# A change to a kernel

A Trainium2 kernel in raw Bass. Each change is traced through the code before it is run; then its result is given, and at the end why.

## The inputs

From the reference program:

~~~python
D_MODEL = 1024
BATCH = 1
SEQ = 256
DEPTH = 2
N_MIXERS = 4
D_FF = 2816
NORM_EPS = 1e-6
GN_EPS = 1e-5
ROPE_THETA = 10000.0
Q_BLOCK = 128
NEG_INF = -1e30
A_HEADS = 16
A_HEAD_DIM = 64
A_PATTERNS = ((128, 1), (512, 4), (2048, 16))
A_GROUPS = len(A_PATTERNS)
A_WIDTH = A_GROUPS * A_HEADS * A_HEAD_DIM
B_HEADS = 16
B_NOPE = 64
B_ROPE = 32
B_QK = B_NOPE + B_ROPE
B_VDIM = 64
B_Q_RANK = 384
B_KV_RANK = 256
C_HEADS = 8
C_KDIM = 128
C_VDIM = 256
C_CHUNK = 128
D_WIDTH = 1024
D_BLOCKS = 4
D_BLOCK = D_WIDTH // D_BLOCKS
D_CONV = 4
LRU_C = 8.0
f32 = jnp.float32
CTX_LEN = 256
GRID_W = 64
MLP_HIDDEN = 4 * D_MODEL
N_MOD = 6
NEG_INF_2 = -1e30
ATTN_HEADS = 16
ATTN_KV_HEADS = 4
ATTN_GROUP = ATTN_HEADS // ATTN_KV_HEADS
HEAD_DIM = D_MODEL // ATTN_HEADS
WINDOW = 128
ATTN_BLOCK = 128
ROPE_BASE = 10000.0
ROPE_AXIS_DIM = HEAD_DIM // 2
ROPE_FREQS = ROPE_AXIS_DIM // 2
GLA_HEADS = 4
GLA_KEY_DIM = D_MODEL // 2
GLA_VAL_DIM = D_MODEL
GLA_DK = GLA_KEY_DIM // GLA_HEADS
def setup_inputs(seed=0):
    out = dict(first_inputs(seed))
    for name, value in second_inputs(seed + 1).items():
        if name != "x":
            out[name + "_2"] = value
    return out
def setup_inputs(seed=0):
    import zlib
    import numpy as np
    out = dict(_drawn_inputs(seed))
    spreads = {}
    factors = {'a_q_gain': 5.801,
     'a_k_gain': 6.342,
     'b_q_a_gain': 6.968,
     'b_kv_a_gain': 3.906,
     'b_q_gain': 7.056,
     'b_k_gain': 6.516,
     'g_pre_mix_2': 5.454,
     'g_post_mix_2': 28.539,
     'g_pre_mlp_2': 23.847,
     'g_post_mlp_2': 31.843,
     'attn_sink_2': 8.0,
     'gla_gate_bias_2': 4.216,
     'gla_g_norm_2': 56.04}
    for name, (base, spread) in spreads.items():
        noise = np.random.default_rng([zlib.crc32(name.encode()), seed]).standard_normal(out[name].shape)
        drawn = base * np.exp(spread * noise) if base else spread * noise
        out[name] = jnp.asarray(drawn.astype(out[name].dtype))
    for name, factor in factors.items():
        out[name] = (out[name] * factor).astype(out[name].dtype)
    return out
~~~

## The kernel

This version passes the check below. Parts that the changes do not touch are left out, as marked.

~~~python
import math
import numpy as np
import concourse.bass as bass
import concourse.mybir as mybir
from concourse.alu_op_type import AluOpType as ALU
F32 = mybir.dt.float32
F32R = mybir.dt.float32r
I32 = mybir.dt.int32
ACT = mybir.ActivationFunctionType
AX = mybir.AxisListType.X
D = 1024
KT = 8
FF = 2816
NEG = -1e30
EPS = 1e-6
# ... lines 16 to 38 left out
    for tb in range(2):
# ... lines 40 to 55 left out
    for tb in range(2):
# ... lines 57 to 69 left out
    for at, half in ((0, 32), (32, 16)):
# ... lines 71 to 81 left out
    def up(self, key):
        assert key not in self.fresh, key
        self.fresh.add(key)
        self.n += self.step
        self.at[key] = self.n
        return self.handle, self.step
    def name(self, key):
        self.at[key] = self.n
class Idle:
    def then_inc(self, handle, step):
        return self
# ... lines 93 to 95 left out
    tensor_reduce = tensor_tensor_reduce = tensor_tensor_scan = copy_predicated = reciprocal = memset = dma_start = any
class Lane:
    def __init__(self, engine, counting):
        self.e, self.counting, self.past = engine, counting, {}
    def wait_ge(self, signal, key):
        if self.counting:
            return
        value = signal.at[key]
        if self.past.get(signal, 0) < value:
            self.past[signal] = value
            self.e.wait_ge(signal.handle, value)
# ... lines 107 to 113 stand in the diff
class Program:
    def __init__(self, nc, A, out):
# ... lines 116 to 118 left out
        self.raws = [Signal(nc.alloc_semaphore(f"raw{i}"), 16) for i in range(NRAW)]
        self.signals = [*s.values(), *self.raws]
# ... lines 121 to 127 stand in the diff
        self.v_step, self.y_dve, self.mod = s["v_step"], s["y_dve"], s["mod"]
        self.ones, self.sq, self.powd, self.mul, self.hl = s["ones"], s["sq"], s["powd"], s["mul"], s["hl"]
# ... lines 130 to 178 left out
        self.rstd = f("rstd", 512)[:]
# ... lines 180 to 185 left out
        self.ONES = f("ONES", 128)[:]
        self.MH = f("MH", 16)[:]
# ... lines 188 to 203 left out
        self.PS = nc.alloc_psum_tensor("PS", [128, 8, 512], F32)
# ... lines 205 to 262 left out
        self.nXF = [v(H, 4096 + 2048 * i, [128, 2048]) for i in range(2)]
# ... lines 264 to 357 left out
    def act_begin(self, n=1, held=0):
        act = self.act
        for i in range(n):
            self.act_begun += 1
            while self.act_split < len(self.parted) and self.parted[self.act_split] < self.act_begun + AHEAD - (held if i + 1 == n else 0):
# ... lines 363 to 368 left out
                act.e.activation(self.WH[q % NW][:, 0:nk * nn], self.raw[j % NRAW][:, 0:nk * nn], ACT.Copy).then_inc(*self.hi.up(j))
                self.act_split += 1
    def dve_begin(self, n=1, held=0):
        dve = self.dve
        for i in range(n):
            self.dve_begun += 1
            while self.dve_split < len(self.parted) and self.parted[self.dve_split] < self.dve_begun + AHEAD - (held if i + 1 == n else 0):
# ... lines 376 to 378 left out
                dve.wait_ge(self.hi, j)
# ... lines 380 to 382 left out
    def pe_bank(self, b):
        for signal, key in self.bank[b]:
            self.pe.wait_ge(signal, key)
    def empties(self, banks, *by):
        for b in banks:
            self.bank[b] = by
    def mm(self, out, l, r, start, stop, skip=False):
        return self.pe.e.matmul(out, l, r, start=start, stop=stop, skip_group_check=skip)
# ... lines 391 to 409 left out
    def pe_linear(self, src, x, b0, T, name, tag="", mid=None):
# ... lines 411 to 414 left out
        for k0 in range(0, nk_all, step):
            nk = min(step, nk_all - k0)
            c, wh, wl = self.pe_chunk(src[k0 * 128:(k0 + nk) * 128, :], nk, nn, tag)
            for b in range(nb):
# ... lines 419 to 421 left out
                for k in range(nk):
                    kt = k0 + k
                    xh, xl, ready = x(kt)
                    pe.wait_ge(self.lo, c)
                    for signal, key in ready:
                        pe.wait_ge(signal, key)
                    if kt == 0:
                        self.pe_bank(b0 + b)
                    o = slice(b * 128, b * 128 + 128)
                    m = self.mm3(out, (wh[:, k, o], wl[:, k, o]), (xh, xl), kt == 0, kt == nk_all - 1)
            m.then_inc(*self.lin.up(c))
            if mid and k0 + 2 * step >= nk_all and k0 + step < nk_all:
                mid()
        self.lin.name(name)
    def pe_tokens(self, src, tag, h, b, at, name, wtag=""):
# ... lines 437 to 439 left out
        for tb in range(2):
            xs = slice(tb * 128, tb * 128 + 128)
            for k in range(KT):
                pe.wait_ge(self.lo, c)
                pe.wait_ge(self.xl, (tag, k))
                if k == 0:
                    self.pe_bank(b)
                m = self.mm3(self.PS[:, b, tb * at:tb * at + nn], (self.XH[h][:, k, xs], self.XL[h][:, k, xs]), (wh[:, k, :], wl[:, k, :]), k == 0, k == KT - 1)
        m.then_inc(*self.lin.up(c))
        self.lin.name(name)
# ... lines 450 to 463 stand in the diff
        for tb in range(2):
            for q in range(2):
                at = 2048 + 1024 * q + 128 * tb
                pe.wait_ge(self.sq, (sq, q))
                pe.wait_ge(self.ones, "ones")
                m = self.mm(self.PS[:, b, 256 + tb:257 + tb], self.TMP[:, at:at + 128], self.ONES[:, 0:1], q == 0, q == 1)
        m.then_inc(*self.summed.up(tag))
    def pe_spread(self, tag, h, b):
        pe = self.pe
        dg = self.std[:, 256 * h:256 * h + 256]
        for tb in range(2):
            o = slice(128 * tb, 128 * tb + 128)
            pe.wait_ge(self.mean, tag)
            self.pe_bank(b)
            pe.wait_ge(self.diag, (tag, tb))
            self.mm(self.PS[:, b, 256 + 128 * tb:384 + 128 * tb], self.ONES, dg[:, o], True, True).then_inc(*self.spread.up((tag, tb)))
    def dve_mean(self, tag, h, ps, summed):
# ... lines 481 to 486 stand in the diff
        pool.wait_ge(self.ones, "ones")
        pool.e.tensor_tensor(T[:, 0:2], T[:, 2:4], self.MH[:, 0:2], ALU.pow).then_inc(*self.powd.up(tag))
    def dve_spread(self, tag, h, b):
        dve, ps, dg, rs = self.dve, self.PS[:, b, 256:512], self.std[:, 256 * h:256 * h + 256], self.rstd[:, 256 * h:256 * h + 256]
        for tb in range(2):
            dve.wait_ge(self.powd, tag)
            dve.wait_ge(self.ld_ident, "ident")
            dve.e.tensor_scalar(dg[:, 128 * tb:128 * tb + 128], self.ident, self.TR[:, 4 * h + tb:4 * h + tb + 1], None, ALU.mult).then_inc(*self.diag.up((tag, tb)))
        dve.wait_ge(self.spread, (tag, 1))
        dve.e.tensor_copy(rs, ps).then_inc(*self.rstd_.up(tag))
    def pool_fold(self, SQ, key):
        pool = self.pool
        pool.e.tensor_tensor(SQ[:, 0:2], SQ[:, 0:2], SQ[:, 2:4], ALU.add).then_inc(*self.p_step.up(("fold", key)))
        pool.wait_ge(self.p_step, ("fold", key))
        pool.e.tensor_tensor(SQ[:, 0], SQ[:, 0], SQ[:, 1], ALU.add).then_inc(*self.sq.up(key))
    def tiles(self, t):
        return t.rearrange("p (k t) -> p k t", k=KT)
    def feed_act(self, tag, q, slot, at, ready, free):
        act, R = self.act, self.R[:, 1]
        for signal, key in ready:
            act.wait_ge(signal, key)
        act.wait_ge(self.col, "all")
        for signal, key in free:
            act.wait_ge(signal, key)
        for k in range(4 * q, 4 * q + 4):
            act.e.activation(self.XH[slot][:, k, :], R[:, k, :], ACT.Copy, scale=self.COL[:, at + k:at + k + 1]).then_inc(*self.xh.up((tag, k)))
    def feed_dve(self, tag, q, slot, at, ready, free):
        dve, R = self.dve, self.R[:, 1]
        for signal, key in ready:
            dve.wait_ge(signal, key)
        dve.wait_ge(self.col, "all")
        for signal, key in free:
            dve.wait_ge(signal, key)
        for k in range(4 * q, 4 * q + 4):
            dve.wait_ge(self.xh, (tag, k))
            dve.e.scalar_tensor_tensor(self.XL[slot][:, k, :], R[:, k, :], self.COL[:, at + k:at + k + 1], self.XH[slot][:, k, :].bitcast(F32), ALU.mult, ALU.subtract).then_inc(*self.xl.up((tag, k)))
    def feed_pool(self, tag, q, ready, free):
        pool, R = self.pool, self.R[:, 1]
        SQ = self.TMP[:, 2048 + 1024 * q:3072 + 1024 * q].rearrange("p (k t) -> p k t", k=4)
        for signal, key in ready:
            pool.wait_ge(signal, key)
        for signal, key in free:
            pool.wait_ge(signal, key)
        pool.e.tensor_tensor(SQ, R[:, 4 * q:4 * q + 4, :], R[:, 4 * q:4 * q + 4, :], ALU.mult).then_inc(*self.p_step.up(("square", tag, q)))
# ... lines 531 to 564 left out
        with self.nc.allow_non_contiguous_dma(reason="256 positions"):
            sp.e.dma_start(self.posi, A["positions"][0].rearrange("(b p) -> p b", p=128)).then_inc(*self.ld_pos.up("pos"))
# ... lines 567 to 573 stand in the diff
    def start_pe(self):
        pe = self.pe
# ... lines 576 to 582 left out
    def residual_pe(self, h):
        for k2 in range(4):
            self.pe_bank(k2)
# ... lines 586 to 589 left out
            self.empties([k2], (self.r_dve if k2 % 2 else self.r_act, (h, k2)))
    def residual_act(self, h):
        act = self.act
        for k2 in (0, 2):
            act.wait_ge(self.turned, ("residual", h, k2))
            act.e.activation(self.R[:, h, 2 * k2:2 * k2 + 2, :].rearrange("p k t -> p (k t)"), self.PS[:, k2, :], ACT.Copy).then_inc(*self.r_act.up((h, k2)))
# ... lines 596 to 617 left out
    def late_act(self):
# ... lines 619 to 621 left out
        act.e.activation(self.sn, self.ang_r, ACT.Sin).then_inc(*self.a_step.up("sin"))
        act.e.activation(self.hs, self.ang_r, ACT.Sin, scale=0.5).then_inc(*self.a_step.up("half"))
        act.wait_ge(self.col, "all")
        act.wait_ge(self.ones, "cond")
        for i in range(2):
            act.e.activation(self.CS[:, :, i], self.COL[:, 221 + 8 * i:229 + 8 * i], ACT.Silu).then_inc(*self.a_step.up(("cond", i)))
    def late_dve(self):
# ... lines 629 to 640 left out
        up = lambda key: self.v_step.up(key)
# ... lines 642 to 665 left out
        dve.wait_ge(self.a_step, "half")
# ... lines 667 to 685 left out
    def swiglu_pe(self, s):
# ... lines 687 to 691 left out
        for g in range(6):
# ... lines 693 to 695 left out
            mid = None
            if g == 0:
                self.pe_cols(tag, 3, tag)
                mid = lambda: self.pe_spread(tag, 1, 3)
            self.pe_linear(win[:, FF + g * 512:FF + g * 512 + nn], x, 4, 256, (tag, "up", g), mid=mid)
# ... lines 701 to 704 left out
        context = s == 3
        H = self.hidden(256, lambda kt: (tag, kt // 4))
        for half in range(2):
            mid = None
            if context and half == 0:
                SQ = self.tiles(self.TMP[:, 2048:4096])
# ... lines 711 to 720 stand in the diff
        return self.TMP[:, 2048 + 1024 * s:2048 + 1024 * s + nb * 256]
    FEEDS = [("dil", 1, 8), ("f2", 0, 24), ("lat", 1, 32), ("grid", None, 0)]
    def swiglu_act(self, s):
        act, tag = self.act, f"f{s}"
        for g in range(6):
# ... lines 726 to 731 left out
            act.e.activation(sg, sg, ACT.Silu).then_inc(*self.silu.up((tag, g)))
# ... lines 733 to 736 left out
            act.e.activation(self.HH[:, g * 1024:g * 1024 + nb * 256], hf, ACT.Copy).then_inc(*self.hh.up((tag, g)))
            if s == 0 and g == 2:
                self.late_act()
        nxt, slot, at = self.FEEDS[s]
        if s == 3:
            act.wait_ge(self.hl, (tag, 5))
# ... lines 743 to 748 stand in the diff
                act.wait_ge(self.res, (tag, half))
                if half == 0:
                    act.wait_ge(self.summed, ("ctx0", 1))
                act.e.activation(self.tiles(self.TMP[:, 2048:4096])[:, 4 * half:4 * half + 4, :], self.R[:, 1, 4 * half:4 * half + 4, :], ACT.Square).then_inc(*self.sq_act.up(("grid", half)))
                if half == 0:
                    self.prenorm_act("ctx0", 0, 0, 0, self.tiles(self.TMP[:, 0:2048]))
    def swiglu_dve(self, s):
        dve, tag, PS = self.dve, f"f{s}", self.PS
        three = lambda t: t.rearrange("p (b t) -> p b t", t=256)
        rs = self.rstd[:, 256:512].unsqueeze(1)
        for g in range(6):
# ... lines 760 to 762 left out
            if g == 0:
                self.dve_mean(tag, 1, PS[:, 3, 256:258], tag)
                self.dve_begin()
                self.dve_spread(tag, 1, 3)
                dve.wait_ge(self.rstd_, tag)
            dve.wait_ge(self.lin, (tag, "gate", g))
            dve.e.tensor_tensor(three(sg), PS[:, 0:nb, 0:256], rs.to_broadcast([128, nb, 256]), ALU.mult).then_inc(*self.gated_.up((tag, g)))
# ... lines 770 to 772 left out
            if g < 2:
                dve.wait_ge(self.summed, tag)
# ... lines 775 to 778 left out
                self.late_dve()
        nxt, slot, at = self.FEEDS[s]
# ... lines 781 to 788 stand in the diff
            elif half == 0:
                self.prenorm_dve("ctx0", 0, 0, 0, self.tiles(self.TMP[:, 0:2048]), [(self.lin, (tag, "up", 5))])
    def swiglu_pool(self, s):
        pool, tag = self.pool, f"f{s}"
        three = lambda t: t.rearrange("p (b t) -> p b t", t=256)
        rs = self.rstd[:, 256:512].unsqueeze(1)
        self.pool_pow(tag, 1)
        for g in range(6):
# ... lines 797 to 799 left out
            pool.wait_ge(self.silu, (tag, g))
            pool.e.tensor_tensor(three(sg), three(sg), rs.to_broadcast([128, nb, 256]), ALU.mult).then_inc(*self.mul.up((tag, g)))
            pool.wait_ge(self.hh, (tag, g))
            pool.e.tensor_tensor(self.HL[:, o], hf, self.HH[:, o].bitcast(F32), ALU.subtract).then_inc(*self.hl.up((tag, g)))
        nxt = self.FEEDS[s][0]
        if s < 3:
            for half in range(2):
                self.feed_pool(nxt, half, [(self.res, (tag, half))], [])
            return
        SQ = self.tiles(self.TMP[:, 2048:4096])
# ... lines 810 to 816 stand in the diff
        return [(self.turned, ("residual", 1, 3)), (self.weighed, ("dil", 3, 7)), (self.lin, ("f1", "out", 1)), (self.weighed, ("lat", 3, 3))][s]
    def x_free(self, tag):
# ... lines 819 to 823 left out
    def squares_act(self, tag, h, SQ, ready):
        act = self.act
        for q in range(2):
# ... lines 827 to 838 stand in the diff
        rs = self.rstd[:, 256 * h:256 * h + 256]
        dve.wait_ge(self.rstd_, tag)
        dve.wait_ge(self.mod, (l, 24 * sub // 4 + 3))
        for signal, key in free:
            dve.wait_ge(signal, key)
        for k in range(KT + 2):
            if k < KT:
                dve.e.scalar_tensor_tensor(XF[:, k, :], self.R[:, h, k, :], gain[:, k:k + 1], rs, ALU.mult, ALU.mult).then_inc(*self.v_step.up(("prenorm", tag, k)))
            if k >= 2:
                j = k - 2
                dve.wait_ge(self.xh, (tag, j))
                dve.e.scalar_tensor_tensor(self.XL[h][:, j, :], XF[:, j, :], bias[:, j:j + 1], self.XH[h][:, j, :].bitcast(F32), ALU.add, ALU.subtract).then_inc(*self.xl.up((tag, j)))
    def modulation_pe(self):
        pe, PS = self.pe, self.PS
        def turn(l, n, b2):
            pe.wait_ge(self.evac, ("mod", l, n))
            self.pe_bank(b2)
            for i in range(4):
                m = self.mm(PS[:, b2, 2 * i:2 * i + 2], self.MR[:, i * 128:i * 128 + 128], self.CST[:, SEL:SEL + 2], True, True)
# ... lines 858 to 860 left out
        before = None
        for l in range(2):
            w = self.A["w_mod_2"][l]
            for n in range(12):
                for k0 in (0, 4):
                    c, wr, _ = self.pe_chunk(w[k0 * 128:k0 * 128 + 512, n * 512:n * 512 + 512], 4, 512, "mod")
                    pe.wait_ge(self.raws[c % NRAW], c)
                    pe.wait_ge(self.a_step, ("cond", 1))
# ... lines 869 to 916 left out
        before = None
# ... lines 918 to 938 left out
    def turn_o_act(self, tag, h):
        act = self.act
        for k2 in range(4):
            act.wait_ge(self.turned, (tag, "o", k2))
            act.e.activation(self.XH[h][:, 2 * k2:2 * k2 + 2, :].rearrange("p k t -> p (k t)"), self.PS[:, k2, :], ACT.Copy).then_inc(*self.xh.up((tag, 2 * k2)))
    def turn_o_dve(self, tag, h):
        dve = self.dve
        for k2 in range(4):
            o = slice(2 * k2, 2 * k2 + 2)
            dve.wait_ge(self.xh, (tag, 2 * k2))
# ... lines 949 to 952 left out
        for half in range(2):
# ... lines 954 to 957 left out
        for half in range(2):
# ... lines 959 to 962 left out
        for half in range(2):
# ... lines 964 to 967 left out
        for half in range(2):
# ... lines 969 to 972 left out
        tb, j = divmod(r, 2)
# ... lines 974 to 979 left out
        pe, PS = self.pe, self.PS
# ... lines 981 to 1083 left out
        act, PS = self.act, self.PS
# ... lines 1085 to 1145 left out
    def dilated_dve(self):
        dve, PS = self.dve, self.PS
        ss, rs = self.small[:, 16:24], self.small[:, 24:32]
# ... lines 1149 to 1226 left out
    def dilated_pool(self):
        pool = self.pool
        ss, rs = self.small[:, 16:24], self.small[:, 24:32]
        XR, QR = [self.TMP[:, 512 * i:512 * i + 512] for i in range(2)], [self.TMP[:, 1024 + 512 * i:1536 + 512 * i] for i in range(2)]
# ... lines 1231 to 1248 left out
                pool.e.tensor_scalar(rs, ss, 1.0 / 64, EPS, ALU.mult, ALU.add).then_inc(*self.p_step.up(key("mean")))
# ... lines 1250 to 1269 left out
        pe, PS = self.pe, self.PS
# ... lines 1271 to 1292 left out
        def up(src, kt0, nk, nn, b0, name):
            c, wh, wl = self.pe_chunk(src, nk, nn)
            for tb in range(2):
                xs = slice(tb * 128, tb * 128 + 128)
                for k in range(nk):
                    pe.wait_ge(self.lo, c)
                    pe.wait_ge(self.xl, ("latc", kt0 + k))
                    if k == 0:
                        self.pe_bank(b0 + tb)
                    m = self.mm3(PS[:, b0 + tb, 0:nn], (self.bCH[:, kt0 + k, xs], self.bCL[:, kt0 + k, xs]), (wh[:, k, :], wl[:, k, :]), k == 0, k == nk - 1)
            m.then_inc(*self.lin.up(c))
            self.lin.name(name)
# ... lines 1305 to 1370 left out
    def latent_act(self):
        act, PS, sm, CQ = self.act, self.PS, self.small, self.bCQ
# ... lines 1373 to 1375 left out
        SQ = [self.bT[0], self.bT3]
# ... lines 1377 to 1386 left out
        before = (self.evac, ("lat", "in", 2))
        for tb in range(2):
# ... lines 1389 to 1392 left out
        for tb in range(2):
# ... lines 1394 to 1456 left out
    def latent_dve(self):
        dve, PS, sm, CQ = self.dve, self.PS, self.small, self.bCQ
        rs, sskr = sm[:, 20:24], sm[:, 24:26]
# ... lines 1460 to 1463 left out
        SQ, XR = [self.bT[0], self.bT3], [four(self.bT[1]), four(self.TMP[:, 2048:2816])]
# ... lines 1465 to 1471 left out
        for tb in range(2):
# ... lines 1473 to 1538 left out
        for hs in range(-1, 4):
# ... lines 1540 to 1557 left out
            dve.e.reciprocal(rd, den).then_inc(*self.v_step.up(("lat", "recip", hs)))
# ... lines 1559 to 1565 left out
    def latent_pool(self):
        pool, sm, CQ = self.pool, self.small, self.bCQ
        ss, rs = sm[:, 16:20], sm[:, 20:24]
        ss8, rs8 = [sm[:, 32:40], sm[:, 128:136]], [sm[:, 40:48], sm[:, 136:144]]
        four = lambda t: t.rearrange("p (b h d) -> p b h d", b=2, h=4)
        XR = [four(self.bT[1]), four(self.TMP[:, 2048:2816])]
        T2 = [four(self.bT2), four(self.TMP[:, 1536:1792])]
        def rstd(ss, rs, n, d, key):
            pool.e.tensor_scalar(rs, ss, 1.0 / d, EPS, ALU.mult, ALU.add).then_inc(*self.p_step.up(("lat", "mean", key)))
            pool.wait_ge(self.p_step, ("lat", "mean", key))
            pool.e.tensor_tensor(rs, rs, self.MH[:, 0:n], ALU.pow).then_inc(*self.norm.up(("lat", *key)))
        self.tokens_pow("lat")
        pool.wait_ge(self.sq_act, ("lat", "c", 1, 1))
# ... lines 1579 to 1634 left out
    def to_y_act(self, key, half, h, p, lin, first, last, free=()):
        act = self.act
        y, SQ = self.y_of(half, h)
        for signal, k in free:
            act.wait_ge(signal, k)
        if first:
            act.wait_ge(self.lin, lin)
            if last:
                act.e.activation(SQ, p, ACT.Square).then_inc(*self.sq_act.up(key))
            act.e.activation(y, p, ACT.Copy).then_inc(*self.y_act.up(key))
        elif last:
            act.wait_ge(self.y_dve, key)
            act.e.activation(SQ, y, ACT.Square).then_inc(*self.sq_act.up(key))
# ... lines 1648 to 1653 left out
    def y_fold_pool(self, key, h):
        self.pool.wait_ge(self.sq_act, key)
        self.pool_fold(self.y_of(0, h)[1], key)
    def gated_dve(self, tag, h, q, l, sub, rms, y):
        dve = self.dve
        Y, g, rs = self.Y[:, h], self.MA[:, l, 2 * sub + 1, :, 1 - h], self.rstd[:, 256 * h:256 * h + 256]
        R = self.R[:, h, 4 * q:4 * q + 4, :]
        dve.wait_ge(self.rstd_, rms)
        dve.wait_ge(*y)
        dve.wait_ge(self.mod, (l, 6 * sub + 5))
        dve.wait_ge(self.summed, (rms, 1))
        for k in range(4 * q, 4 * q + 4):
            t = dve.e.scalar_tensor_tensor(Y[:, k, :], Y[:, k, :], g[:, k:k + 1], rs, ALU.mult, ALU.mult)
# ... lines 1667 to 1669 left out
    def gated_pool(self, tag, h, q, l, sub, rms, y):
        pool = self.pool
        Y4, R = self.Y[:, h, 4 * q:4 * q + 4, :], self.R[:, h, 4 * q:4 * q + 4, :]
        g, rs = self.MA[:, l, 2 * sub + 1, 4 * q:4 * q + 4, 1 - h], self.rstd[:, 256 * h:256 * h + 256]
        pool.wait_ge(self.rstd_, rms)
        pool.wait_ge(*y)
        pool.wait_ge(self.mod, (l, 6 * sub + 5))
        pool.wait_ge(self.summed, (rms, 1))
        pool.e.tensor_tensor(Y4, Y4, rs.unsqueeze(1).to_broadcast([128, 4, 256]), ALU.mult).then_inc(*self.p_step.up((tag, "gate", 1)))
# ... lines 1679 to 1682 left out
    def last_products_pe(self, t, src, xs, tags, first):
        YSQ = [self.tiles(self.TMP[:, 2048 * h:2048 * h + 2048]) for h in range(2)]
        SQ = self.tiles(self.nSQ[0])
        self.pe_linear(src[:, 0:512], xs, 0, 512, (t, "o", 0))
        self.empties(range(4), self.y_made(first, (t, 0, 0)))
        def hooks():
            yield
            yield
            self.pe_sums(t + "y1", 1, 0, YSQ[1], self.sq, (t, 0, 1), 0, True)
            yield
            self.pe_sums(t + "y0", 0, 0, YSQ[0], self.sq, (t, 0, 0), 2, True)
            yield
# ... lines 1695 to 1727 stand in the diff
        pe = self.pe
        blocks = [self.pe_chunk(src[512 * i:512 * i + 512, :], 4, 512) for i in range(2)]
        next(hooks, None)
        for h in (1, 0):
            for b in range(4):
                bank, at = out(h, b)
                for kt in range(KT):
                    c, wh, wl = blocks[kt // 4]
                    xh, xl, ready = xs(kt)
                    pe.wait_ge(self.lo, c)
                    for signal, key in ready:
                        pe.wait_ge(signal, key)
                    if kt == 0:
                        self.pe_bank(bank)
                    o = slice(b * 128, b * 128 + 128)
                    m = self.mm3(self.PS[:, bank, at:at + 256], (wh[:, kt % 4, o], wl[:, kt % 4, o]), (xh[:, h], xl[:, h]), kt == 0, kt == KT - 1)
# ... lines 1744 to 1754 left out
    def last_products_act(self, t, first, l, sub, free):
        self.act_begin(2)
        for h in (1, 0):
# ... lines 1758 to 1774 stand in the diff
        self.dve_begin(2)
        if not first:
            for h in (1, 0):
                self.to_y_dve((t, 0, h), 0, h, self.y_banks(0, h), (t, "o", 0), before(0, h))
# ... lines 1779 to 1811 stand in the diff
            early = (lambda: self.pe_sums(t + "y1", 1, 0, SQ, self.sq, (t, 0, 1), 0, True)) if half else None
# ... lines 1813 to 1835 stand in the diff
    def last_product_dve(self, t, first, l, sub, n_chunks, nxt, before):
        PS = self.PS
        for half in range(2):
# ... lines 1839 to 1858 stand in the diff
        per, nb = 4096 // T, 1024 // T
# ... lines 1860 to 1882 left out
    def mlp_act(self, l):
# ... lines 1884 to 1888 left out
        for grp in range(32 // per):
            for i in range(per // 4):
# ... lines 1891 to 1894 left out
                for j in range(0, 4, nb):
# ... lines 1896 to 1901 left out
                    elif u == 1:
                        act.wait_ge(self.summed, ("glan1", 1) if l else ("gridn0", 1))
# ... lines 1904 to 1907 left out
                    act.e.activation(HH[:, v * 1024:v * 1024 + 1024], hf, ACT.Copy).then_inc(*self.hh.up(("mlp", l, grp, v)))
# ... lines 1909 to 1941 left out
    def mlp_pool(self, l):
# ... lines 1943 to 1949 left out
        for grp in range(32 // per):
            for v in range(4):
# ... lines 1952 to 1960 left out
                pool.wait_ge(self.hh, key)
# ... lines 1962 to 1971 left out
    def grid_pe(self):
        pe, PS, TMP = self.pe, self.PS, self.TMP
# ... lines 1974 to 1976 left out
        tags = ("ctx0", "grid")
        def proj(n, b0):
            c, wh, wl = self.pe_chunk(w_qkv[:, 256 * n:256 * n + 256], 8, 256, "grid")
            for tb in range(4):
                h, o = tb // 2, tb % 2
                xs = slice(o * 128, o * 128 + 128)
                for k in range(KT):
                    pe.wait_ge(self.lo, c)
                    pe.wait_ge(self.xl, (tags[h], k))
                    if k == 0:
                        self.pe_bank(b0 + h)
# ... lines 1988 to 1995 left out
        next(pk), next(pk)
# ... lines 1997 to 2006 stand in the diff
                pass
        for g in range(4):
# ... lines 2009 to 2011 left out
            self.pe_bank(b)
# ... lines 2013 to 2017 left out
        def queries(g):
# ... lines 2019 to 2024 left out
            for pair in range(2):
# ... lines 2026 to 2028 left out
                self.pe_bank(b)
# ... lines 2030 to 2034 left out
        def scores(g, i0):
# ... lines 2036 to 2041 left out
            for j in range(2):
                rows = slice(64 * j, 64 * j + 64)
                self.mm(PS[:, 4 + j, 0:n], self.cQT[g % 2][rows, pair, tb * 128:tb * 128 + 128], self.cKT[rows, g, 0:n], True, True).then_inc(*self.scored.up(("grid", g, i0 + j)))
                self.empties([4 + j], (self.maxed, ("grid", g, i0 + j)))
        def turn_p(g, i):
# ... lines 2047 to 2049 left out
            pe.wait_ge(self.expd, ("grid", g, i))
# ... lines 2051 to 2056 left out
        def pv(g, i):
# ... lines 2058 to 2063 left out
            for k in range(n):
                m = self.mm(PS[:, 7, o * 256 + hd * 64:o * 256 + hd * 64 + 64], self.cPT[i % 2][:, k * 128:k * 128 + 128], self.cV[:, k, g * 64:g * 64 + 64], k == 0, k == n - 1)
# ... lines 2066 to 2070 left out
        nxt = iter(())
        for n in range(34):
            g, p = divmod(n, 8)
            if n < 32:
                if p == 0 and g < 3:
                    nxt = queries(g + 1)
                scores(g, 2 * p)
                next(nxt, None)
# ... lines 2079 to 2088 left out
    def grid_act(self):
        act, PS, TMP = self.act, self.PS, self.TMP
        xr = TMP[:, 0:512]
        qf = [TMP[:, 1024 + 1024 * i:2048 + 1024 * i].rearrange("p (b n) -> p b n", b=4) for i in range(2)]
# ... lines 2093 to 2098 stand in the diff
        act.wait_ge(self.summed, ("grid", 1))
        act.wait_ge(self.xl, ("grid", 7))
# ... lines 2101 to 2131 left out
        def score(g, i):
# ... lines 2133 to 2137 left out
            act.e.activation(self.cSM[u][:, 0:n + 1], self.cSM[u][:, 0:n + 1], ACT.Exp, bias=nm[:, u:u + 1], scale=0.125, accum_out=dens[seg][:, 4 * o + hd:4 * o + hd + 1]).then_inc(*self.expd.up(("grid", g, i)))
# ... lines 2139 to 2148 left out
        nxt = iter(())
        for n in range(34):
            g, p = divmod(n, 8)
            if n < 32:
                if p == 0 and g < 3:
                    nxt = queries(g + 1)
# ... lines 2155 to 2158 left out
            if n < 32:
                score(g, 2 * p + 1)
                next(nxt, None)
# ... lines 2162 to 2164 left out
    def grid_dve(self):
        dve, PS = self.dve, self.PS
        sk8 = self.small[:, 88:104]
        mx, nm = self.small[:, 104:108], self.small[:, 108:112]
# ... lines 2169 to 2176 stand in the diff
            dve.e.tensor_copy(self.cKT[:, g, :], PS[:, 4 + g % 2, :]).then_inc(*self.emptied.up(("grid", "k", g)))
        self.dve_begin()
# ... lines 2179 to 2188 left out
            dve.e.tensor_tensor_reduce(SM[:, 0:n], PS[:, b, 0:n], self.CST[:, 512 * o:512 * o + n], 1.0, col, ALU.add, ALU.max, mx[:, u:u + 1]).then_inc(*self.maxed.up(("grid", g, i)))
            dve.e.tensor_copy(SM[:, n:n + 1], col)
            dve.wait_ge(self.maxed, ("grid", g, i))
            dve.e.tensor_scalar(nm[:, u:u + 1], mx[:, u:u + 1], -0.125, None, ALU.mult).then_inc(*self.v_step.up(("grid", "neg", g, i)))
# ... lines 2193 to 2199 left out
            dve.e.tensor_copy(self.cPT[1][:, 0:n * 128], PS[:, self.bank_of["grid", "p", g, i], 0:n * 128]).then_inc(*self.emptied.up(("grid", "p", g, i)))
        def pv(g, i):
# ... lines 2202 to 2205 left out
            dve.e.reciprocal(rd, dens[seg]).then_inc(*self.v_step.up(("grid", "recip", g, seg)))
# ... lines 2207 to 2229 left out
    def grid_pool(self):
# ... lines 2231 to 2233 left out
        qf = [TMP[:, 1024 + 1024 * i:2048 + 1024 * i].rearrange("p (b n) -> p b n", b=4) for i in range(2)]
        KD = TMP[:, 1024:3072].rearrange("p (b g u d) -> p b g u d", b=4, g=4, u=2)
# ... lines 2236 to 2242 stand in the diff
            if n in (2, 3):
                pool.wait_ge(self.turned, ("grid", "q", n - 2, 1))
# ... lines 2245 to 2253 left out
                pool.e.tensor_tensor(x[:, b], x[:, b], C[:, b].unsqueeze(1).to_broadcast([128, 4, 64]), ALU.mult).then_inc(*self.p_step.up(("grid", "cos", n, b)))
# ... lines 2255 to 2259 left out
    def gla_sp(self):
# ... lines 2261 to 2265 left out
        sp.wait_ge(self.summed, ("mlp0y0", 1))
# ... lines 2267 to 2272 left out
    def gla_pe(self):
        pe, PS = self.pe, self.PS
# ... lines 2275 to 2281 left out
        for k in range(KT):
            xh, xl, _ = self.x_both(("mlp0n1", "mlp0n0"))(k)
# ... lines 2284 to 2302 left out
        def gates(h):
            for z in range(2):
# ... lines 2305 to 2308 left out
                self.mm(PS[:, z, :], self.gUP[:, d, h * 128:h * 128 + 128], self.gD, True, True).then_inc(*self.gla_mm.up(("gates", h, d)))
# ... lines 2310 to 2337 left out
        def chunks(h, d, fill):
# ... lines 2339 to 2343 left out
            for tb in range(2):
                o = slice(tb * 128, tb * 128 + 128)
                self.mm(PS[:, b, o], self.gki[d][:, o], gqd[:, o], True, True).then_inc(*self.scored.up(("gla", h, d, tb)))
# ... lines 2347 to 2411 left out
    def gla_act(self):
        act, PS = self.act, self.PS
# ... lines 2414 to 2419 left out
        act.e.activation(self.GDH, self.gWD.rearrange("p (k e r) -> p k e r", e=2, k=KT), ACT.Copy).then_inc(*self.a_step.up(("gla", "down")))
# ... lines 2421 to 2425 left out
        def gates(h):
            a, g, b, X = self.gla_x(h)
            for d in range(2):
                z = d
                bias = self.COL[:, 213 + 4 * d + h:214 + 4 * d + h]
# ... lines 2431 to 2512 left out
    def gla_dve(self):
        dve, PS = self.dve, self.PS
        lat = lambda v: v[:, 256:512].rearrange("p (c t) -> p c t", t=64)
        rs = self.small[:, 178:180]
# ... lines 2517 to 2525 left out
        def gates(h):
            a, g, b, X = self.gla_x(h)
            for d in range(2):
                z = d
                bias = self.COL[:, 213 + 4 * d + h:214 + 4 * d + h]
# ... lines 2531 to 2610 left out
    def gla_pool(self):
        pool = self.pool
        lat = lambda v: v[:, 256:512].rearrange("p (c t) -> p c t", t=64)
        ss, rs = self.small[:, 176:178], self.small[:, 178:180]
# ... lines 2615 to 2710 left out
~~~

## The check

Each version is built for the chip and then run in the instruction-level simulator with its race detector on. The run must end, and the outputs must be finite and agree with the reference within bounds. A version can fail by a data race, a semaphore race, a deadlock, NaN or inf, wrong values, a read of memory that it has not written, or a refusal by the build. The simulator fills memory that was never written with NaN and refuses most reads of bytes that still belong to an earlier tile.

## Change 1, to the kernel above

~~~diff
--- before.py
+++ after.py
@@ -107,7 +107,7 @@
 LOADS = ["ld_x", "ld_ctx", "ld_rows", "ld_ident", "ld_consts", "ld_gains", "ld_pos", "ld_masks", "ld_gate"]
 SIGNALS = [
     "lin", "turned", "summed", "spread", "scored", "weighed", "modded", "gla_mm",
-    "hi", "r_act", "xh", "hh", "silu", "sq_act", "evac", "expd", "a_step", "y_act",
+    "hi", "r_act", "xh", "hh", "silu", "sq_act", "root", "evac", "expd", "a_step", "y_act",
     "lo", "r_dve", "col", "xl", "mean", "diag", "rstd", "gated", "prod", "res", "maxed", "rotated", "emptied", "o_done", "v_step", "y_dve", "mod",
     "ones", "sq", "powd", "mul", "hl", "p_step", "norm", "res_pool",
 ]
@@ -121,7 +121,7 @@
         self.lin, self.turned, self.summed, self.spread = s["lin"], s["turned"], s["summed"], s["spread"]
         self.scored, self.weighed, self.modded, self.gla_mm = s["scored"], s["weighed"], s["modded"], s["gla_mm"]
         self.hi, self.r_act, self.xh, self.hh, self.silu = s["hi"], s["r_act"], s["xh"], s["hh"], s["silu"]
-        self.sq_act, self.evac, self.expd, self.a_step, self.y_act = s["sq_act"], s["evac"], s["expd"], s["a_step"], s["y_act"]
+        self.sq_act, self.root, self.evac, self.expd, self.a_step, self.y_act = s["sq_act"], s["root"], s["evac"], s["expd"], s["a_step"], s["y_act"]
         self.lo, self.r_dve, self.col, self.xl, self.mean = s["lo"], s["r_dve"], s["col"], s["xl"], s["mean"]
         self.diag, self.rstd_, self.gated_, self.prod, self.res = s["diag"], s["rstd"], s["gated"], s["prod"], s["res"]
         self.maxed, self.rotated, self.emptied, self.o_done = s["maxed"], s["rotated"], s["emptied"], s["o_done"]
@@ -450,14 +450,14 @@
     def pe_sums(self, tag, h, q, SQ, signal, key, b, folded):
         pe = self.pe
         ks = [4 * q] if folded else range(4 * q, 4 * q + 4)
-        for tb in range(2):
-            for k in ks:
-                pe.wait_ge(signal, key)
-                pe.wait_ge(self.ones, "ones")
-                if q == 0:
-                    self.pe_bank(b + tb)
-                m = self.mm(self.PS[:, b + tb, 0:1], SQ[:, k, 128 * tb:128 * tb + 128], self.ONES[:, 0:1], k == 0, q == 1 and k == ks[-1])
+        for k in ks:
+            pe.wait_ge(signal, key)
+            pe.wait_ge(self.ones, "ones")
+            if q == 0:
+                self.pe_bank(b)
+            m = self.mm(self.PS[:, b, 0:256], self.ONES, SQ[:, k, :], k == 0, q == 1 and k == ks[-1])
         m.then_inc(*self.summed.up((tag, q)))
+        self.empties([b], (self.root, tag))
     def pe_cols(self, tag, b, sq):
         pe = self.pe
         self.pe_bank(b)
@@ -481,6 +481,14 @@
         dve, T = self.dve, self.TR[:, 4 * h:4 * h + 4]
         dve.wait_ge(self.summed, summed)
         dve.e.tensor_scalar(T[:, 2:4], ps, 1.0 / D, EPS, ALU.mult, ALU.add).then_inc(*self.mean.up(tag))
+    def act_root(self, tag, h, b):
+        act = self.act
+        act.wait_ge(self.summed, (tag, 1))
+        act.e.activation(self.rstd[:, 256 * h:256 * h + 256], self.PS[:, b, 0:256], ACT.Sqrt, scale=1.0 / D, bias=self.MH[:, 8:9]).then_inc(*self.root.up(tag))
+    def dve_invert(self, tag, h):
+        dve, rs = self.dve, self.rstd[:, 256 * h:256 * h + 256]
+        dve.wait_ge(self.root, tag)
+        dve.e.reciprocal(rs, rs).then_inc(*self.rstd_.up(tag))
     def pool_pow(self, tag, h):
         pool, T = self.pool, self.TR[:, 4 * h:4 * h + 4]
         pool.wait_ge(self.mean, tag)
@@ -567,7 +575,8 @@
     def start_pool(self):
         pool = self.pool
         pool.e.memset(self.ONES, 1.0).then_inc(*self.ones.up("one"))
-        pool.e.memset(self.MH, -0.5).then_inc(*self.ones.up("ones"))
+        pool.e.memset(self.MH[:, 8:16], EPS).then_inc(*self.ones.up("eps"))
+        pool.e.memset(self.MH[:, 0:8], -0.5).then_inc(*self.ones.up("ones"))
         pool.e.memset(self.CS, 0.0).then_inc(*self.ones.up("cond"))
         for q in range(2):
             self.feed_pool("f0", q, [(self.r_act, (1, 2 * q)), (self.r_dve, (1, 2 * q + 1))], [])
@@ -711,10 +720,6 @@
                 mid = lambda: [self.pe_sums("ctx0", 0, q, SQ, self.sq, ("ctx0", q), 5, True) for q in range(2)]
             self.pe_linear(wout[:, half * 512:half * 512 + 512], H, 4 * half, 256, (tag, "out", half), mid=mid)
             self.empties(range(4 * half, 4 * half + 4), (self.res, (tag, half)))
-            if context and half == 0:
-                self.empties([5, 6], (self.mean, "ctx0"))
-                self.pe_spread("ctx0", 0, 5)
-                self.empties([5], (self.rstd_, "ctx0"))
     def sg(self, s, nb):
         return self.TMP[:, 1024 * s:1024 * s + nb * 256]
     def hf(self, s, nb):
@@ -743,6 +748,8 @@
             self.squares_act("ctx0", 0, self.tiles(self.TMP[:, 2048:4096]), [])
         for half in range(2):
             self.act_begin(6)
+            if s == 3 and half == 0:
+                self.act_root("ctx0", 0, 5)
             if s < 3:
                 self.feed_act(nxt, half, slot, at, [(self.res, (tag, half))], self.x_free(nxt))
             else:
@@ -781,8 +788,7 @@
         for half in range(2):
             self.dve_begin(6)
             if s == 3 and half == 0:
-                self.dve_mean("ctx0", 0, PS[:, 5:7, 0], ("ctx0", 1))
-                self.dve_spread("ctx0", 0, 5)
+                self.dve_invert("ctx0", 0)
             self.res_dve(tag, half, 0.5)
             if s < 3:
                 self.feed_dve(nxt, half, slot, at, [(self.res, (tag, half))], self.x_free(nxt))
@@ -810,7 +816,6 @@
         for q in range(2):
             pool.wait_ge(self.sq_act, ("ctx0", q))
             self.pool_fold(SQ[:, 4 * q:4 * q + 4], ("ctx0", q))
-        self.pool_pow("ctx0", 0)
         pool.wait_ge(self.sq_act, ("grid", 0))
         self.pool_fold(SQ[:, 0:4], ("grid", 0))
     def h_free(self, s):
@@ -827,12 +832,14 @@
             for signal, key in ready[q] if ready else ():
                 act.wait_ge(signal, key)
             act.e.activation(SQ[:, 4 * q:4 * q + 4, :], self.R[:, h, 4 * q:4 * q + 4, :], ACT.Square).then_inc(*self.sq_act.up((tag, q)))
-    def prenorm_act(self, tag, h, l, sub, XF):
+    def prenorm_act(self, tag, h, l, sub, XF, mid=None):
         act = self.act
         bias = self.MOD[:, l, 24 * sub:24 * sub + 8, 1 - h]
         for k in range(KT):
             act.wait_ge(self.v_step, ("prenorm", tag, k))
             act.e.activation(self.XH[h][:, k, :], XF[:, k, :], ACT.Identity, bias=bias[:, k:k + 1]).then_inc(*self.xh.up((tag, k)))
+            if mid and k == 1:
+                mid()
     def prenorm_dve(self, tag, h, l, sub, XF, free):
         dve = self.dve
         gain, bias = self.MA[:, l, 2 * sub, :, 1 - h], self.MOD[:, l, 24 * sub:24 * sub + 8, 1 - h]
@@ -1695,33 +1702,21 @@
             self.empties([4, 5], self.y_made(first, (t, 1, 1)))
             yield
             self.pe_sums(t + "y1", 1, 1, YSQ[1], self.sq_act, (t, 1, 1), 0, False)
-            self.empties([0, 1], (self.mean, t + "y1"))
-            yield
-            self.pe_spread(t + "y1", 1, 0)
-            self.empties([0], (self.rstd_, t + "y1"))
+            yield
             yield
         self.pe_halves_of(src[:, 512:1024], xs, tags, lambda h, b: ((4 if h else 6) + b // 2, 256 * (b % 2)), hooks(), (t, "o", 1))
         self.empties([6, 7], self.y_made(first, (t, 1, 0)))
         for q in range(2):
             self.pe_sums(t + "n1", 1, q, YSQ[1], self.sq_act, (t + "n1", q), 4, False)
-        self.empties([4, 5], (self.mean, t + "n1"))
         self.pe_mods.send((1, 6))
-        self.pe_spread(t + "n1", 1, 4)
-        self.empties([4], (self.rstd_, t + "n1"))
         self.pe_sums(t + "y0", 0, 1, YSQ[0], self.sq_act, (t, 1, 0), 2, False)
-        self.empties([2, 3], (self.mean, t + "y0"))
         def rest():
             yield
-            self.pe_spread(t + "y0", 0, 2)
-            self.empties([2], (self.rstd_, t + "y0"))
             yield
             yield
             yield
             for q in range(2):
                 self.pe_sums(t + "n0", 0, q, SQ, self.sq_act, (t + "n0", q), 6, False)
-            self.empties([6, 7], (self.mean, t + "n0"))
-            self.pe_spread(t + "n0", 0, 6)
-            self.empties([6], (self.rstd_, t + "n0"))
             yield
         return rest()
     def pe_halves_of(self, src, xs, tags, out, hooks, name):
@@ -1758,17 +1753,19 @@
             self.to_y_act((t, 0, h), 0, h, self.y_banks(0, h), (t, "o", 0), first, True, free)
         self.act_begin(2, 1)
         self.to_y_act((t, 1, 1), 1, 1, self.y_banks(1, 1), ((t, "o", 1), 1), first, True)
-        self.act.wait_ge(self.summed, (t + "y1", 1))
+        self.act_root(t + "y1", 1, 0)
         self.squares_act(t + "n1", 1, self.tiles(self.TMP[:, 2048:4096]), [[(self.res, (t, 1, q))] for q in range(2)])
         self.to_y_act((t, 1, 0), 1, 0, self.y_banks(1, 0), ((t, "o", 1), 0), first, True)
+        self.act_root(t + "n1", 1, 4)
         self.fill_act(1)
         self.act.wait_ge(self.lin, ((t, "o", 1), 0))
-        self.prenorm_act(t + "n1", 1, *self.next_norm(l, sub), self.tiles(self.nXF[1]))
+        self.prenorm_act(t + "n1", 1, *self.next_norm(l, sub), self.tiles(self.nXF[1]), lambda: self.act_root(t + "y0", 0, 2))
         self.act_settle()
     def next_norm(self, l, sub):
         return (l, 1) if sub == 0 else (l + 1, 0)
     def rest_act(self, t, l, sub):
         self.squares_act(t + "n0", 0, self.tiles(self.nSQ[0]), [[(self.res_pool, (t, 0, 0))], [(self.res, (t, 0, 1))]])
+        self.act_root(t + "n0", 0, 6)
         self.prenorm_act(t + "n0", 0, *self.next_norm(l, sub), self.tiles(self.nXF[0]))
     def last_products_dve(self, t, first, l, sub, before):
         PS = self.PS
@@ -1779,33 +1776,25 @@
         self.dve_begin(2, 1)
         if not first:
             self.to_y_dve((t, 1, 1), 1, 1, self.y_banks(1, 1), ((t, "o", 1), 1), before(1, 1))
-        self.dve_mean(t + "y1", 1, PS[:, 0:2, 0], (t + "y1", 1))
-        self.dve_spread(t + "y1", 1, 0)
+        self.dve_invert(t + "y1", 1)
         for q in range(2):
             self.gated_dve(t, 1, q, l, sub, t + "y1", self.y_made(first, (t, q, 1)))
         if not first:
             self.to_y_dve((t, 1, 0), 1, 0, self.y_banks(1, 0), ((t, "o", 1), 0), before(1, 0))
-        self.dve_mean(t + "n1", 1, PS[:, 4:6, 0], (t + "n1", 1))
         self.dve_mods.send(6)
-        self.dve_spread(t + "n1", 1, 4)
+        self.dve_invert(t + "n1", 1)
         self.prenorm_dve(t + "n1", 1, *self.next_norm(l, sub), self.tiles(self.nXF[1]), [(self.lin, ((t, "o", 1), 0))])
-        self.dve_mean(t + "y0", 0, PS[:, 2:4, 0], (t + "y0", 1))
     def rest_dve(self, t, first, l, sub):
-        self.dve_spread(t + "y0", 0, 2)
+        self.dve_invert(t + "y0", 0)
         self.gated_dve(t, 0, 1, l, sub, t + "y0", self.y_made(first, (t, 1, 0)))
-        self.dve_mean(t + "n0", 0, self.PS[:, 6:8, 0], (t + "n0", 1))
-        self.dve_spread(t + "n0", 0, 6)
+        self.dve_invert(t + "n0", 0)
         self.dve.wait_ge(self.res_pool, (t, 0, 0))
         self.prenorm_dve(t + "n0", 0, *self.next_norm(l, sub), self.tiles(self.nXF[0]), [])
     def last_products_pool(self, t):
         for h in (1, 0):
             self.y_fold_pool((t, 0, h), h)
-        self.pool_pow(t + "y1", 1)
-        self.pool_pow(t + "n1", 1)
-        self.pool_pow(t + "y0", 0)
     def rest_pool(self, t, first, l, sub):
         self.gated_pool(t, 0, 0, l, sub, t + "y0", self.y_made(first, (t, 0, 0)))
-        self.pool_pow(t + "n0", 0)
     def last_product_pe(self, t, src, xs, first, nxt):
         SQ = self.tiles(self.TMP[:, 2048:4096])
         for half in range(2):
@@ -1813,23 +1802,19 @@
             self.pe_linear(src[:, half * 512:half * 512 + 512], xs, 4 * half, 256, (t, "o", half), mid=early)
             self.empties(range(4 * half, 4 * half + 4), self.y_made(first, (t, half, 1)))
         self.pe_sums(t + "y1", 1, 1, SQ, self.sq_act, (t, 1, 1), 0, False)
-        self.empties([0, 1], (self.mean, t + "y1"))
-        self.pe_spread(t + "y1", 1, 0)
-        self.empties([0], (self.rstd_, t + "y1"))
         if nxt:
             self.pe_mods.send((0, 2))
             for q in range(2):
                 self.pe_sums(t + "n1", 1, q, self.tiles(self.nSQ[1]), self.sq_act, (t + "n1", q), 4, False)
-            self.empties([4, 5], (self.mean, t + "n1"))
-            self.pe_spread(t + "n1", 1, 4)
-            self.empties([4], (self.rstd_, t + "n1"))
     def last_product_act(self, t, first, l, sub, n_chunks, nxt, free):
         for half in range(2):
             self.act_begin(n_chunks)
             self.to_y_act((t, half, 1), half, 1, self.PS[:, 4 * half:4 * half + 4, 0:256], (t, "o", half), first, True, free)
+        self.act_root(t + "y1", 1, 0)
         if nxt:
             self.act.wait_ge(self.lin, (t, "o", 1))
             self.squares_act(t + "n1", 1, self.tiles(self.nSQ[1]), [[(self.res, (t, 1, q))] for q in range(2)])
+            self.act_root(t + "n1", 1, 4)
             self.fill_act(0)
             self.act_settle()
             self.prenorm_act(t + "n1", 1, *self.next_norm(l, sub), self.tiles(self.nXF[1]))
@@ -1839,20 +1824,15 @@
             self.dve_begin(n_chunks)
             if not first:
                 self.to_y_dve((t, half, 1), half, 1, PS[:, 4 * half:4 * half + 4, 0:256], (t, "o", half), before(half, 1))
-        self.dve_mean(t + "y1", 1, PS[:, 0:2, 0], (t + "y1", 1))
-        self.dve_spread(t + "y1", 1, 0)
+        self.dve_invert(t + "y1", 1)
         for q in range(2):
             self.gated_dve(t, 1, q, l, sub, t + "y1", self.y_made(first, (t, q, 1)))
         if nxt:
             self.dve_mods.send(2)
-            self.dve_mean(t + "n1", 1, PS[:, 4:6, 0], (t + "n1", 1))
-            self.dve_spread(t + "n1", 1, 4)
+            self.dve_invert(t + "n1", 1)
             self.prenorm_dve(t + "n1", 1, *self.next_norm(l, sub), self.tiles(self.nXF[1]), [(self.lin, (t, "o", 1))])
     def last_product_pool(self, t, nxt):
         self.y_fold_pool((t, 0, 1), 1)
-        self.pool_pow(t + "y1", 1)
-        if nxt:
-            self.pool_pow(t + "n1", 1)
     def mlp_pe(self, l):
         w_in, w_out = self.A["w_mlp_in_2"][l], self.A["w_mlp_out_2"][l]
         T = 256 if l else 512
@@ -1997,10 +1977,7 @@
         SQ = self.tiles(TMP[:, 2048:4096])
         self.pe_sums("grid", 1, 0, SQ, self.sq, ("grid", 0), 4, True)
         self.pe_sums("grid", 1, 1, SQ, self.sq_act, ("grid", 1), 4, False)
-        self.empties([4, 5], (self.mean, "grid"))
         next(pv_)
-        self.pe_spread("grid", 1, 4)
-        self.empties([4], (self.rstd_, "grid"))
         next(pv_)
         for p in (pk, pv_):
             for _ in p:
@@ -2093,6 +2070,7 @@
         KD = TMP[:, 1024:3072].rearrange("p (b g u d) -> p b g u d", b=4, g=4, u=2)
         nm, dens = self.small[:, 108:112], [self.small[:, 160 + 8 * i:168 + 8 * i] for i in range(2)]
         self.act_begin()
+        self.act_root("grid", 1, 4)
         self.prenorm_act("grid", 1, 0, 0, self.tiles(TMP[:, 0:2048]))
         heads = PS[:, 0, :].rearrange("p (b g d) -> p b g d", b=2, g=4)
         act.wait_ge(self.lin, ("grid", "in", 4))
@@ -2169,8 +2147,7 @@
         dens, rd = [self.small[:, 160 + 8 * i:168 + 8 * i] for i in range(2)], self.small[:, 116:124]
         dve.e.tensor_scalar(sk8, self.small[:, 232:248], 8.0, None, ALU.mult).then_inc(*self.v_step.up(("grid", "sink")))
         self.dve_begin()
-        self.dve_mean("grid", 1, PS[:, 4:6, 0], ("grid", 1))
-        self.dve_spread("grid", 1, 4)
+        self.dve_invert("grid", 1)
         self.prenorm_dve("grid", 1, 0, 0, self.tiles(self.TMP[:, 0:2048]), [(self.res, ("f3", 1))])
         for g in range(4):
             dve.wait_ge(self.turned, ("grid", "k", g))
@@ -2236,7 +2213,6 @@
         C = self.CST[:, AX_C:AX_C + 128].rearrange("p (b d) -> p b d", b=2)
         Sn = self.CST[:, AX_S:AX_S + 128].rearrange("p (b d) -> p b d", b=2)
         parts = lambda t: t.rearrange("p h (a u f) -> p h a u f", a=2, u=2)
-        self.pool_pow("grid", 1)
         for n in (4, 0, 1, 2, 3):
             pool.wait_ge(self.evac, ("grid", "in", n, 1))
             pool.wait_ge(self.ld_ident, "ident")
~~~

### Trace

1. Hunks in order.
 - `SIGNALS` and `Program` gain the semaphore `root`, in the list row beside `sq_act` and `evac`.
 - `pe_sums` uses one bank `b`, columns 0:256, with all of `ONES` stationary, and sets `empties([b], (self.root, tag))`.
 - New `act_root` (ACT, PSUM to `rstd`) and `dve_invert` (reciprocal in place).
 - `start_pool` splits the `MH` memset: columns 8:16 hold EPS, 0:8 hold -0.5.
 - swiglu s == 3, PE/ACT/DVE/Pool: ctx0 sums stay in bank 5; mean, pow and spread go.
 - `prenorm_act` gains `mid`, run after k == 1.
 - `last_products_*` and `rest_*`: y1 in bank 0, n1 in 4, y0 in 2, n0 in 6.
 - `last_product_*`: y1 in bank 0, n1 in 4.
 - grid: sums in bank 4, root on ACT, invert on DVE, Pool pow gone.

2. Arithmetic of `pe_sums`. The stationary `ONES` is [128,128] and the moving `SQ[:, k, :]` is [128,256], so every partition of `PS[:, b, 0:256]` gets the sum over the 128 input partitions. Columns 0:256 fp32 are 1 KiB, inside one bank. Unfolded q = 0 runs k = 0..3 with start at k = 0; q = 1 runs k = 4..7 with stop at 7. Folded runs k = 0 or k = 4, where `pool_fold` leaves its result. Mixed y1 (folded q = 0, plain q = 1) starts at 0 and stops at 7. Then sqrt(sum/1024 + EPS) and its reciprocal equal the old pow(-0.5). Values agree.

3. Operand legality. ACT reads PSUM fp32 and writes SBUF fp32. Its bias is a [128,1] SBUF operand, a form the Trainium skill's ScalarE page allows. The same page routes reciprocals to VectorE and keeps Sqrt on ScalarE, which is the split here; the sqrt error it measures is 58 ULP, far below a normalisation's needs. `dve_invert` reads and writes exactly the same range, so there is no partial overlap.

4. Is `MH[:, 8:9]` written before ACT reads it? Pool's memsets raise `ones` in the order one, eps, ones, cond. ACT waits `self.ones, "cond"` in `late_act` during s == 0, before any `act_root`. That closes it. Does any reader of `MH` want -0.5 beyond column 7? Visible readers take 0:2 and 0:n; the paired statistics in sight are 2, 4 or 8 wide (`small[:, 16:24]`, `sm[:, 32:40]`). `tokens_pow` and some pow lines are left out; nothing printed goes past 8.

5. ctx0. ACT issues `squares_act`, `act_begin(6)`, then `act_root`, which waits `summed ("ctx0", 1)`. PE makes those sums in `mid` at the fifth chunk of out-half 0, waiting for Pool's folds of squares ACT has already issued. PE half 1 reaches bank 5 and waits `root ctx0`. Could `act_begin(6)` need half 1 first? The old order already made PE's half 1 wait for DVE's rstd, which came after `dve_begin(6)`, itself waiting `hi` from that same `act_begin(6)`. No new edge leads back. Bank 6 keeps its earlier owner and no sum touches it.

6. `rstd` has a new writer, ACT, while DVE and Pool read it.
 - y1 then n1 on h = 1: `squares_act(n1)` waits both `res (t,1,q)`, raised after the `gated_dve` reads of rs. Closed before `act_root(n1)`.
 - y0 then n0 on h = 0: `squares_act(n0)` waits `res_pool (t,0,0)` and `res (t,0,1)`. Closed.
 - The next y1 or y0 over an old prenorm: `prenorm_act` waited `v_step` for all eight k, each raised by the DVE reader.
 - grid over f3: ACT waited `hl ("f3", 5)`, after Pool's `mul`, and DVE's gated reads feed the silu.
 The reciprocal raises `rstd_`, which every reader waits.

7. Banks in `last_products`. Old `empties([0, 1], ...)` covered bank 1; now bank 1 keeps `y_made(first, (t,0,0))`, set for range(4), and nothing writes it between. `pe_mods.send((1, 6))` appears to take banks 1 and 6, and both owners are completed evacuations. Bank 3 is likewise. Bank 0's `root` owner is set at q = 0, but q = 1 does not call `pe_bank`, so PE does not wait on itself. The yield counts of `hooks` and `rest` are unchanged.

8. Order in `last_products`. PE: n1 sums, mods, y0 sums. ACT: `act_root(y1)`, n1 squares, `to_y_act` (1,0), `act_root(n1)`, `fill_act(1)`, then prenorm with y0's root after k = 1. n1's sums come before the mods on PE, so the n1 root needs nothing from `fill_act(1)`. y0's sums come after the mods, and `fill_act(1)` is issued before that root. DVE supplies `v_step` 0 and 1 after inverting n1, with no y0 dependence. Closed.

9. Order in `last_product` with nxt. PE sends `(0, 2)` to the mods before n1's sums; ACT now waits for n1's sums in `act_root(n1)` before `fill_act(0)`. Is there a cycle? `turn` waits `evac ("mod", l, n)`, an ACT signal, and `fill_act(0)` may raise it. If one send both fills bank 0 and turns that same n, PE waits for ACT and ACT for PE. `before = None` ahead of the loop points to a turn deferred by one n, whose evacuation an earlier fill made; then no cycle follows. Lines 869 to 916 and `fill_act` are left out, so the cycle is not shown.

10. Waits removed with Pool's pows. In grid, Pool later writes `KD` in `TMP[:, 1024:3072]`, overlapping `SQ`, which PE sums read. The old wait on `mean` covered that. Now Pool first waits `evac ("grid", "in", ...)`, which ACT raises after `act.wait_ge(self.summed, ("grid", 1))`. Closed. `gated_pool` still waits `rstd_` and `summed (rms, 1)`. In ctx0, ACT waits `summed ("ctx0", 1)` before overwriting `SQ`, and Pool's grid fold waits `sq_act ("grid", 0)`.

11. Grid PE. Bank 4 is owned by `root grid`, raised by ACT right after `act_begin()`. The projections between sums and prenorm do not wait for it. Bank 5 keeps `res ("f3", 1)`, the reader of swiglu's last output. Every printed `pe_sums` tag (ctx0, grid, y0, y1, n0, n1) has one `act_root` and one `dve_invert`, under the same `nxt` guard, so `fresh` sees no repeated key.

12. Weighing. No certain fault stands. The riskiest new accesses are ACT's writes of `rstd`, closed by the `res` and `res_pool` waits in `squares_act`. The largest remaining doubt is a deadlock from `act_root(n1)` ahead of `fill_act(0)`, which rests on lines left out; a wide `MH` reader is a smaller one. The forecast is a pass, with deadlock the likeliest failure.

Verdict before the run: it passes the check (chance of passing: 64 in 100).

### Result

The version passed the check. It also gave the right result on a Trainium2 chip.

## Why change 1 passed

A near version deadlocked:

~~~text
DeadlockException: Deadlock detected!
simulate(): machine quiescent with 54 timeline(s) still parked — deadlock:
  core 0 I-10418: parked on SemWait { wait: SyncWait { sync_type: semaphore, id: 114, ant_name: Some("root"), wait_mode: sem_ge_imm, wait_value: Some(1), wait_reg: None }, receive_overhead_ns: 29 }
  core 0 I-10435: pa
~~~

From that version to this one:

~~~diff
--- before.py
+++ after.py
@@ -749,4 +749,6 @@
         for half in range(2):
             self.act_begin(6)
+            if s == 3 and half == 0:
+                self.act_root("ctx0", 0, 5)
             if s < 3:
                 self.feed_act(nxt, half, slot, at, [(self.res, (tag, half))], self.x_free(nxt))
@@ -757,5 +759,4 @@
                 act.e.activation(self.tiles(self.TMP[:, 2048:4096])[:, 4 * half:4 * half + 4, :], self.R[:, 1, 4 * half:4 * half + 4, :], ACT.Square).then_inc(*self.sq_act.up(("grid", half)))
                 if half == 0:
-                    self.act_root("ctx0", 0, 5)
                     self.prenorm_act("ctx0", 0, 0, 0, self.tiles(self.TMP[:, 0:2048]))
     def swiglu_dve(self, s):
~~~

The tightest place is the end of `swiglu_dve` for s == 3. There `self.dve_invert("ctx0", 0)` stands before `self.res_dve(tag, half, 0.5)`, so DVE waits for `root` of ctx0 before it can raise `res` of ("f3", 0).

ACT must therefore raise that root before it waits for the same `res`. The line `self.act_root("ctx0", 0, 5)`, placed right after `self.act_begin(6)` and ahead of `act.wait_ge(self.res, (tag, half))`, does this. It needs only `summed` of ("ctx0", 1), which PE makes in half 0's `mid` from squares already issued.

The near version called it after that `res` wait and the grid Square. ACT then waits for DVE's `res` while DVE waits for ACT's `root`: a two-engine cycle. The message shows a wait on `root` with `wait_value: Some(1)`. Among the printed calls ctx0 is the first `act_root`, so I-10418 waits for ctx0's root. It is either DVE's wait in `dve_invert` or PE's wait for bank 5 in out-half 1; the message does not name the engine. The cycle needs only DVE's wait, and PE's would be stuck behind it. The second pair is cut off in the message. The rule comes from the code: each queue meets its waits in program order.

The trace in hindsight. The forecast was right. Step 5 came nearest: it placed `act_root` after `act_begin(6)` and found that "No new edge leads back". It tested the edge through PE's bank 5 and `act_begin(6)`, but never wrote down that DVE inverts ctx0 before raising `res` of f3, the edge that broke the near version. Its fifth chunk recounts correctly, with 22 k-tiles in steps of 4 and the hook after k0 = 16. Steps 4, 7, 9 and 10 leaned on left-out lines: pow widths, the banks taken by the mods, `fill_act`, and who raises `evac`. The pass settles the cycle feared in step 9 for this version and gives no sign of a wide `MH` reader; the right chip result agrees.

To carry over. When a statistic moves to another engine, list for both engines the order of the new signal against the waits they already share. The producer must raise it before waiting on anything the consumer raises only after receiving it.
